# A change to a kernel

A Trainium2 kernel in raw Bass. Each change is traced through the code before it is run; then its result is given, and at the end why.

## The inputs

From the reference program:

~~~python
D_MODEL = 1024
BATCH = 1
SEQ = 512
DEPTH = 1
DEC_BATCH = 8
DEC_SEQ = 1
PAST_LEN = 2048
PAGE_SIZE = 128
HEAD_DIM = 64
CONV_W = D_MODEL // 2
CONV_K = 3
SB_HEADS = D_MODEL // 128
SB_W = SB_HEADS * HEAD_DIM
SB_BLOCK = 128
SB_BIAS_INIT = -6.0
DIL_GROUPS = ((128, 1), (512, 4), (2048, 16))
DIL_HEADS_PER_GROUP = D_MODEL // 256
DIL_HEADS = DIL_HEADS_PER_GROUP * len(DIL_GROUPS)
DIL_W = DIL_HEADS * HEAD_DIM
DIL_OUT = DIL_HEADS_PER_GROUP * HEAD_DIM
DIL_SPAN = 128
D_FF = 4 * D_MODEL
REL_BUCKETS = 32
REL_MAX_EXACT = 16
REL_MAX_DIST = 2048
N_BRANCH = 3
RMS_EPS = 1e-6
SPLIT_SIZES = (CONV_W,) * 3 + (SB_W,) * 3 + (DIL_W,) * 3 + (D_MODEL,) * N_BRANCH
N_IN = sum(SPLIT_SIZES)
SPLIT_POINTS = tuple(int(s) for s in np.cumsum(SPLIT_SIZES)[:-1])
kernel_name = "hybrid_conv_stickbreak_dilated_decoder_step"
~~~

The reference program's inputs, by name, type and shape:

~~~text
x_prompt: float32 [1, 512, 1024]
x_sample: float32 [8, 1, 1024]
cache_sb_k: float32 [1, 160, 128, 8, 64]
cache_sb_v: float32 [1, 160, 128, 8, 64]
cache_win128_k: float32 [1, 8, 128, 4, 64]
cache_win128_v: float32 [1, 8, 128, 4, 64]
cache_win512_k: float32 [1, 8, 512, 4, 64]
cache_win512_v: float32 [1, 8, 512, 4, 64]
cache_win2048_k: float32 [1, 8, 2048, 4, 64]
cache_win2048_v: float32 [1, 8, 2048, 4, 64]
state_conv: float32 [1, 8, 2, 512]
page_table: int32 [8, 16]
norm_mix_g: float32 [1, 1024]
w_in: float32 [1, 1024, 8448]
b_gate: float32 [1, 3, 1024]
conv_w: float32 [1, 3, 512]
w_branch_conv: float32 [1, 512, 1024]
w_branch_sb: float32 [1, 512, 1024]
b_sb: float32 [1, 8]
w_branch_dil: float32 [1, 256, 1024]
w_out: float32 [1, 1024, 1024]
norm_mlp_g: float32 [1, 1024]
w_mlp_up: float32 [1, 1024, 4096]
w_mlp_down: float32 [1, 4096, 1024]
rel_bias: float32 [32, 12]
norm_final_g: float32 [1024]
~~~

## The kernel

This version passes the check below. Parts that the changes do not touch are left out, as marked.

~~~python
import math
from contextlib import ExitStack
import numpy as np
import concourse.bass as bass
from concourse import mybir
F32 = mybir.dt.float32
F32R = mybir.dt.float32r
BF16 = mybir.dt.bfloat16
I32 = mybir.dt.int32
ALU = mybir.AluOpType
ACT = mybir.ActivationFunctionType
AX = mybir.AxisListType
P = 128
D = 1024
S = 512
NB = 8
TOK = S + NB
HALF = TOK // 2
KC = D // P
HD = 64
SBH = 8
DIL = ((128, 1), (512, 4), (2048, 16))
NG = 3
GH = 4
PAGES = 16
QB = S // P
# ... lines 27 to 30 left out
BW = 512
# ... lines 32 to 41 left out
        out.append(dict(kind=kind, tile=tile, src=src, col=col, nkc=nkc, jobs=jobs))
    def proj(kind, tile, col):
        unit(kind, tile, "w_in", col, KC, [(kind, 0, KC, "x", tile)])
    for kind, col, tiles in (("sq", SQ, 4), ("sk", SK, 4), ("sv", SV, 4), ("dq", DQ, 6), ("dk", DK, 6), ("dv", DV, 6)):
# ... lines 46 to 48 left out
        for kind, col in (("cc", CC), ("ch", CH), ("cb", CB)):
# ... lines 50 to 60 left out
    for half in range(2):
# ... lines 62 to 84 left out
GSEQ = (0, 4, 2, 3, 1, 5, 6)
# ... lines 86 to 88 left out
def gate_tiles(q):
    return q % 3, 2 + 2 * (q // 3)
U_GATE = [u for u in range(NUNITS) if gated(u) and UNITS[u]["tile"] % 2 == 0]
TICKS = []
_late = []
for _u, _unit in enumerate(UNITS[:U_END]):
    if _unit["kind"] == "sgate":
        if _unit["tile"] % 2 == 0:
            _q = _unit["tile"] // 2
# ... lines 98 to 101 left out
    if _unit["kind"] == "sdown" and _unit["tile"] % 2 == 0:
        for _j in range(7):
            TICKS.append((_u, ("prod", 0, KC // 2, None, _unit["tile"] // 2), _j, _j == 6))
    for _j, _job in enumerate(_unit["jobs"]):
        for _h in range(2):
# ... lines 107 to 110 left out
for _h in range(2):
# ... lines 112 to 115 left out
for _k, (_u, _job, _h, _l) in enumerate(TICKS):
    FIRST_TICK.setdefault(_u, _k)
    LAST_TICK[_u] = _k
# ... lines 119 to 125 stand in the diff
    return UNITS[u]["kind"] == "sdown"
def pair_of(u):
    return UNITS[u]["tile"] // 2
NPAIRS = SEVEN * KC // 2
# ... lines 130 to 154 stand in the diff
def pair_ticks(g):
    if g % (KC // 2):
# ... lines 157 to 162 left out
    for _after, _ticks in zip((SUMS_AFTER, HIGHS_AFTER, LOWS_AFTER, PLAIN_LOWS_AFTER), pair_ticks(_g)):
# ... lines 164 to 167 left out
for _n in range(2 * DFF // P):
    _t, _c, _h = _n // 2, place_of(_n // 2), _n % 2
# ... lines 170 to 184 left out
GATE_TICK = at("g0", 0, 0)
TANH = {}
for _k, (_u, _job, _h, _l) in enumerate(TICKS):
    if _job[0] in ("g0", "g1", "g2"):
        TANH[_job[0], _job[4], _h] = len(TANH) + 1
    elif _job[0] == "gprod" and _h in (4, 1, 5, 6):
# ... lines 191 to 196 stand in the diff
Y_TICK = END_TICK + KC + 3
Y_PARTS = (((0, 4), (4, 4)), ((0, 3), (3, 3), (6, 2)))
GBANKS = 3
RING = [f"G{i}" for i in range(GBANKS)]
BANK, PREV = [], []
# ... lines 202 to 205 left out
for _k in range(NT):
    _ring = RING if _k < UP_TICK else RING + ["S0", "S1", "Z"]
    _job = TICKS[_k][1]
# ... lines 209 to 306 left out
def make_plan():
    plan = [[] for _ in range(2 * NT)]
# ... lines 309 to 314 stand in the diff
        t_kv[2 * i] = t_kv[2 * i + 1] = t
    add(at("dq", 5) + 1, "qd_zero")
# ... lines 317 to 339 left out
    for g in range(NG):
        for r in range(2):
            add(at("dv", 5) + 1.5 + 2 * g + r, "dv_rows", 2 * g + r)
# ... lines 343 to 348 stand in the diff
        t = v_ticks[i // 2]
        add(t, "v_sum", i)
# ... lines 351 to 365 left out
    for q in range(LSTEPS // 2):
        t = l0 + 2 * q
        add(t, "l_scores", q)
        for m in (2 * q, 2 * q + 1):
# ... lines 370 to 373 left out
            add(t + 4, "l_sum", m)
            if m % QB == QB - 1:
                add(t + 4, "l_out", m // QB)
    t = l0 + LSTEPS
# ... lines 378 to 392 stand in the diff
    add(GATED_TICK - 0.5, "x_hi", 3)
    add(GATED_TICK - 0.5, "x_lo", 3)
    add(gate_tick(GPAIRS - 1, 6) + 1, "x_again")
# ... lines 396 to 409 left out
for _k in range(2 * NT):
# ... lines 411 to 414 left out
        elif _stage in ("l_scores", "l_stat", "l_mul"):
            for _e in range(2):
                use(f"S{_e}", _stage, _n, _e)
        elif _stage in ("sv_rows", "dv_rows", "p_turn", "l_turn", "v_red", "s_turn", "s_vd", "s_red"):
# ... lines 419 to 432 left out
NCV = _n
def decoder_step(nc, x, o):
    ctx = ExitStack()
    with ctx:
        def sem(name):
            return ctx.enter_context(nc.semaphore(name))
# ... lines 439 to 441 left out
        def place(name, shape, col, dt=F32):
            return nc.alloc_sbuf_tensor_at(name, shape, dt, offset=base + 4 * col)
        xh = place("xh", [P, KC, TOK], 0, F32R)
        xl = place("xl", [P, KC, TOK], 4160, F32R)
# ... lines 446 to 453 left out
        c0 = 15872 + (NCV + 7) // 8 * 8
        rstd = place("rstd", [P, TOK], c0)
# ... lines 456 to 459 left out
        R = c0 + 736 + 512
# ... lines 461 to 467 left out
        gmix, gmlp, gfin, bsb, bcol = vec("gmix"), vec("gmlp"), vec("gfin"), vec("bsb"), vec("bcol")
        bgate = vec("bgate").rearrange("p (b k) -> p b k", b=3)
# ... lines 470 to 473 left out
        xraw = place("xraw", [P, KC, TOK], R + 12928)
# ... lines 475 to 491 left out
        bias = place("bias", [P, GH, BW], R)
# ... lines 493 to 508 left out
        convu = place("convu", [P, 2, 2 + TOK], R + 30448)
        convy = place("convy", [P, 4, TOK], R + 7280)
        tg = [place("tg0", [P, 3, TOK], R + 4160), place("tg1", [P, 3, TOK], R + 5720),
              place("tg2", [P, 3, TOK], R), place("tg3", [P, 3, TOK], R + 1560)]
        binh = place("binh", [P, 10, TOK], R + 12944, F32R)
        binl = place("binl", [P, 10, TOK], R + 18144, F32R)
# ... lines 515 to 521 stand in the diff
        xd4 = place("xd4", [P, KC // 2, HALF], R + 7280)
# ... lines 523 to 533 stand in the diff
        aside = place("aside", [P, KC - MR, KC, P], 8320)
# ... lines 535 to 557 left out
        bank = {n: psum(n) for n in (*RING, "S0", "S1", "TR", "OU", "Z")}
# ... lines 559 to 563 left out
        w_hi, w_lo, w_lo_dve, made = sem("w_hi"), sem("w_lo"), sem("w_lo_dve"), sem("made")
        dve_took, tanh_made = sem("dve_took"), sem("tanh_made")
        written = {n: sem(f"written_{n}") for n in ("S0", "S1", "TR", "OU")}
        read = {n: sem(f"read_{n}") for n in ("S0", "S1", "TR", "OU", "Z")}
        act_done, dve_done, pool_done = sem("act_done"), sem("dve_done"), sem("pool_done")
        consts_made = sem("consts_made")
        xsq_made, xacc_made, xln_made, xroot_made = (
            sem(n) for n in ("xsq_made", "xacc_made", "xln_made", "xroot_made"))
        xh_made, xl_made = sem("xh_made"), sem("xl_made")
        kv_in = [sem(f"kv_in{i}") for i in range(KVS)]
        kv_used = sem("kv_used")
        qz_zero, qd_zero_made, qz_made, qd_made = sem("qz_zero"), sem("qd_zero_made"), sem("qz_made"), sem("qd_made")
        p_lnmade, p_wmade, p_amade = sem("p_lnmade"), sem("p_wmade"), sem("p_amade")
        bias_in = sem("bias_in")
        l_first_made, l_made, l_pmade = sem("l_first_made"), sem("l_made"), sem("l_pmade")
# ... lines 579 to 592 stand in the diff
        hn_hi, hn_lo = sem("hn_hi"), sem("hn_lo")
        hsum_made, hvar_made, hln_made, hroot_made = (sem(n) for n in ("hsum_made", "hvar_made", "hln_made", "hroot_made"))
        m_sq, t_made, hid_hi, hid_lo = (sem(n) for n in ("m_sq", "t_made", "hid_hi", "hid_lo"))
        shared_made = sem("shared_made")
        s_made, b_hi, b_lo_dve, b_lo_pool = (sem(n) for n in ("s_made", "b_hi", "b_lo_dve", "b_lo_pool"))
        aside_in = [sem(f"aside_in{i}") for i in range(KC - MR)]
        ysq_made, yg_made, yacc_made, ysum_made, yvar_made, yln_made, yroot_made, y_made = (
            sem(n) for n in ("ysq_made", "yg_made", "yacc_made", "ysum_made", "yvar_made", "yln_made", "yroot_made", "y_made"))
# ... lines 601 to 618 left out
        def half(h):
            return slice(h * HALF, (h + 1) * HALF)
        def plain(g, n):
            return U_PAIR[g] + (n == 2), slice(KC // 2 * (n > 0), KC // 2 * (n > 0) + KC // 2)
        def block_raw(g, j):
            if j in SUM_AT:
                return bsum[:, (4 * g + SUM_AT.index(j)) % NSB]
            u, rows = plain(g, PLAIN_AT.index(j))
            return raw(u)[0][:, rows]
        def block_low(g, j):
            if j in SUM_AT:
                return slow[:, (4 * g + SUM_AT.index(j)) % NSB]
            u, rows = plain(g, PLAIN_AT.index(j))
            return mlow[:, (u - U_MLP) % MR, rows]
        def block_high(g, j):
# ... lines 634 to 650 stand in the diff
                return xdh[:, i], xdl[:, i]
            rows, cols = slice(4 * (j in (4, 5)), 4 * (j in (4, 5)) + 4), half(int(j in (1, 5)))
            return xh[:, rows, cols], xl[:, rows, cols]
        def gate_part(t, b, h):
            return tg[t % 4][:, b, half(h)]
# ... lines 656 to 668 left out
        def full(name, t, h):
            c = place_of(t)
            if name == "B":
# ... lines 672 to 677 stand in the diff
            return (w_lo_dve if on_dve else w_lo), n
# ... lines 679 to 683 left out
        def await_bank(eng, *key):
            name, n = SPOT[key]
            eng.wait_ge(written[name], n + 1)
            return bank[name]
        def await_taken(eng, *key):
            name, n = SPOT[key]
            eng.wait_ge(read[name], n + 1)
        def of(sems, *key):
            return sems[SPOT[key][0]]
        def l_step(m):
            jp, sub, i = m // (2 * QB), m // QB % 2, m % QB
# ... lines 695 to 697 left out
        def in_order(a):
            return a.rearrange("q (p r) -> q p r", r=4)
# ... lines 700 to 705 left out
        def _(sp):
            def load_unit(u):
                unit = UNITS[u]
                if u >= U_ASIDE:
                    sp.wait_ge(made, at("prod", NPAIRS - 1, 6) + 1)
                elif u >= U_MLP + MR and seven(u - MR):
                    sp.wait_ge(made, at("prod", pair_of(u - MR), 6) + 1)
                elif u >= U_MLP + MR:
                    sp.wait_ge(*split(u - MR))
                elif u >= U_MLP:
                    sp.wait_ge(*took(at("yb", KC - 1)))
# ... lines 717 to 723 stand in the diff
                sp.dma_start(slot, x[unit["src"]][unit["col"]]).then_inc(landed, 16)
# ... lines 725 to 744 left out
            first = raw(0)[0]
# ... lines 746 to 813 left out
        def _(pool):
# ... lines 815 to 827 left out
            def split_lo(u):
# ... lines 829 to 835 left out
                nc.gpsimd.tensor_tensor(low(u), raw(u)[0], high(u).bitcast(F32), ALU.subtract).then_inc(w_lo, 1)
            def qd_zero(_):
                pool.wait_ge(xl_made, KC)
                nc.gpsimd.memset(qd[:], 0.0).then_inc(qd_zero_made, 1)
            def plain_low(g, i):
                j = PLAIN_AT[i]
                pool.wait_ge(b_hi, 7 * g + j + 1)
# ... lines 843 to 873 stand in the diff
                        split_lo(v)
# ... lines 875 to 882 left out
        def _(act):
            done = [0]
            def link(ins):
                done[0] += 1
                ins.then_inc(act_done, 1)
                act.wait_ge(act_done, done[0])
            def copy(out, in_, **kw):
                return nc.scalar.activation(out, in_, ACT.Copy, **kw)
# ... lines 891 to 932 left out
            for h in range(2):
                src = await_bank(act, "x_var", h)
                rough_root(rstd[:, half(h)], src, xln_made, xroot_made, h)
# ... lines 936 to 944 stand in the diff
                    if j == 0 and b == 0:
                        await_gate_parts(act, t)
# ... lines 947 to 959 stand in the diff
                    act.wait_ge(l_done, 2)
# ... lines 961 to 985 stand in the diff
                act.wait_ge(*took(at("sq", 3)))
                for e in range(2):
                    rows = slice(HD * e, HD * e + HD)
                    flat = qz[rows].rearrange("p b t c -> p (b t c)")
# ... lines 990 to 993 left out
            def qd_fill(_):
                act.wait_ge(qd_zero_made, 1)
                act.wait_ge(*took(at("dq", 5)))
                for e in range(2):
                    rows = slice(HD * e, HD * e + HD)
# ... lines 999 to 1011 left out
            def dv_rows(n):
# ... lines 1013 to 1067 left out
            def l_weights(m):
                jp, sub, i, blocks = l_step(m)
# ... lines 1070 to 1078 left out
            def l_out(n):
                jp, sub = n // 2, n % 2
# ... lines 1081 to 1088 left out
            def s_soft(_):
# ... lines 1090 to 1096 left out
            def s_vd(_):
                copy(vd[0:24, :], await_bank(act, "s_vd", 0)[0:24, 0:256]).then_inc(read["TR"], 1)
            def s_red(_):
                src = await_bank(act, "s_red", 0)
                copy(o_dT[:, :, S:TOK].rearrange("p t (q j) -> p q t j", q=2),
                     src[:, 0:16].rearrange("p (q t j) -> p q t j", q=2, t=2)).then_inc(read["TR"], 1)
            def branch_split(n):
                b, t = BRANCH_TILES[n]
# ... lines 1105 to 1111 stand in the diff
                if (b, t) == (2, 0):
                    act.wait_ge(kv_used, len(KV))
                    act.wait_ge(l_done, 2)
                    await_taken(act, "s_red", 0)
                src = (convy, o_sbT, o_dT)[b]
                copy(binh[:, n, :], src[:, t, :]).then_inc(bin_hi, 1)
            def mix_split(tile):
                act.wait_ge(mix_ready, 2 * tile + 2)
                copy(mixh[:, tile, :], macc[tile // 4][:, tile % 4, :], scale=0.5).then_inc(mix_hi, 1)
            def h_ready_tile(t):
                act.wait_ge(*took(at("out", t)))
                copy(xh[:, t, :], hT[:, t, :], scale=gmlp[:, t:t + 1]).then_inc(hn_hi, 1)
# ... lines 1124 to 1126 left out
                    act.wait_ge(hacc_made, t)
                nc.scalar.activation(h2[:], hT[:, t, :], ACT.Square).then_inc(h2_made, 1)
# ... lines 1129 to 1135 stand in the diff
                    rough_root(rstdb[:, half(h)], bank[("TR", "OU")[h]], hln_made, hroot_made, h)
            def hidden(k, t, h):
                n = 2 * t + h
                act.wait_ge(*took(k))
# ... lines 1140 to 1171 left out
            for k, (u, job, h, last) in enumerate(TICKS):
# ... lines 1173 to 1184 left out
                if job[0] in ("g0", "g1", "g2"):
                    gate(k, int(job[0][1]), tile, h)
                if job[0] == "gprod":
                    gate_seven(k, tile, h)
                    if k == gate_tick(GPAIRS - 1, 6):
                        nc.scalar.preload_act_table_set("natural_log_exp_and_others")
                for q, n in GHIGH_AFTER.get(k, []):
                    gate_hi(q, n)
                if job[0] == "yb" and h:
                    mix_split(tile)
                if job[0] == "up":
                    hidden(k, tile, h)
                for g, j in HIGHS_AFTER.get(k, []):
                    block_hi(g, j)
                if k >= END_TICK:
# ... lines 1200 to 1209 left out
        def _(dve):
            done = [0]
            def link(ins):
                done[0] += 1
                ins.then_inc(dve_done, 1)
                dve.wait_ge(dve_done, done[0])
            def tt(out, a, b, op):
                return nc.vector.tensor_tensor(out, a, b, op)
            def stt(out, a, scalar, b, op0, op1):
                return nc.vector.scalar_tensor_tensor(out, a, scalar, b, op0, op1)
# ... lines 1220 to 1263 left out
            inputs = dict(sq=sqT, sk=skT, sv=svT, dq=dqT, dk=dkT, dv=dvT)
# ... lines 1265 to 1285 left out
            def block_sum(g, i):
                even, odd = raw(U_PAIR[g]), raw(U_PAIR[g] + 1)
                top, end = slice(0, KC // 2), slice(KC // 2, KC)
# ... lines 1289 to 1301 left out
                else:
                    dve.wait_ge(s_made, 4 * g + 2)
                    a, b, op = even[0][:, end], block_raw(g, SUM_AT[1]), ALU.subtract
                tt(block_raw(g, SUM_AT[i]), a, b, op).then_inc(s_made, 1)
            def sum_low(g, i):
# ... lines 1307 to 1324 stand in the diff
                    hi, lo, full_ = xh[:, 0:4, half(1)], xl[:, 0:4, half(1)], xd1
                else:
# ... lines 1327 to 1382 stand in the diff
                    return
                src = bank[BANK[k]][:, 0:HALF]
                root = rstd[:, half(h)]
                if kind in inputs:
                    if kind == "dv" and tile == 0 and h == 0:
                        dve.wait_ge(sv_out, 16)
                        await_bank(dve, "sv_rows", QB - 1)
                    dve.wait_ge(made, k + 1)
# ... lines 1391 to 1433 stand in the diff
                    dve.wait_ge(made, k + 1)
                    m = macc[tile // 4][:, tile % 4, half(h)]
                    gate = tg[tile % 4][:, g, half(h)]
                    if kind == "yc":
                        stt(m, gate, 1.0, src, ALU.add, ALU.mult).then_inc(dve_took, 1)
# ... lines 1439 to 1447 stand in the diff
                            add.then_inc(mix_ready, 1)
                    if kind == "yb" and h:
                        dve.wait_ge(mix_hi, tile + 1)
                        stt(mixl[tile // 4][:, tile % 4, :], macc[tile // 4][:, tile % 4, :], 0.5, mixh[:, tile, :].bitcast(F32), ALU.mult,
                            ALU.subtract).then_inc(mix_lo, 1)
# ... lines 1453 to 1504 left out
                    nc.vector.tensor_scalar(hvar[:, 0, half(h)], bank[("TR", "OU")[h]][:, 0:HALF], 1.0 / D, EPS, ALU.mult,
                                            ALU.add).then_inc(hvar_made, 1)
# ... lines 1507 to 1521 left out
                nc.vector.tensor_scalar(yvar[:, 0, half(h)], bank[("TR", "OU")[h]][:, 0:HALF], 1.0 / D, EPS, ALU.mult,
                                        ALU.add).then_inc(yvar_made, 1)
# ... lines 1524 to 1635 left out
            def s_soft(_):
# ... lines 1637 to 1641 left out
            def s_vout(_):
# ... lines 1643 to 1647 left out
            def branch_split(n):
# ... lines 1649 to 1659 left out
            def h_low(t):
                dve.wait_ge(hn_hi, t + 1)
# ... lines 1662 to 1668 stand in the diff
                    if stage in stages:
                        stages[stage](n)
# ... lines 1671 to 1701 left out
        def _(pe):
# ... lines 1703 to 1729 left out
            def product(k, part, g, j):
# ... lines 1731 to 1740 left out
                for kc in range(part * KC // 4, (part + 1) * KC // 4):
# ... lines 1742 to 1745 left out
                    ah, al = split_of(name, t, h)
                    mm(out, wh, ah, kc == 0 and j < 4, False, skip_group_check=True)
                    mm(out, wh, al, False, False, skip_group_check=True)
                    ins = mm(out, wl, ah, False, kc == KC // 2 - 1, skip_group_check=True)
                if part:
                    ins.then_inc(made, 1)
# ... lines 1752 to 1760 stand in the diff
                        pe.wait_ge(g_copied, 3 * q + (2, 1, 5).index(j) + 1)
                    elif j == 6:
                        pe.wait_ge(*took(at("gprod", q, 1)))
                    else:
                        pe.wait_ge(*took(PREV[k]))
# ... lines 1766 to 1774 left out
            def project(k, part):
# ... lines 1776 to 1786 left out
                if part == 0:
# ... lines 1788 to 1793 left out
                    elif k >= UP_TICK:
                        pe.wait_ge(read[BANK[k]], len(USES[BANK[k]]))
                    if kind in ("ya", "yb", "yc"):
                        pe.wait_ge(bin_lo, dict(ya=4, yb=8, yc=10)[kind])
                out = bank[BANK[k]][:, 0:HALF]
                for kc in range(part * nkc // 2, (part + 1) * nkc // 2):
                    if k == OUT_TICK:
# ... lines 1801 to 1806 stand in the diff
                    ah = act_h[:, a0 + kc, half(h)]
                    al = mixl[kc // 4][:, kc % 4, half(h)] if what == "mixed" else act_l[:, a0 + kc, half(h)]
# ... lines 1809 to 1814 stand in the diff
                return slice(P * i, P * i + P)
            def rows_of(stage, n, srcs):
                dst = open_bank(pe, stage, n)
                for t, src in enumerate(srcs):
# ... lines 1819 to 1823 left out
            def dv_rows(n):
# ... lines 1825 to 1848 left out
            def p_scores(n):
# ... lines 1850 to 1853 left out
                for e in range(2):
                    t, rows = head((n + e) % SBH)
# ... lines 1856 to 2125 left out
        for kind in "kv":
# ... lines 2127 to 2132 left out
        for kind in "kv":
# ... lines 2134 to 2138 left out
    def in_order(a):
        part = a[:, 2:, 0:S]
        a[:, 2:, 0:S] = part.reshape(P, 4, 4, P).transpose(0, 1, 3, 2).reshape(part.shape)
        return a
# ... lines 2143 to 2151 left out
        for kind, a in (("k", dk), ("v", dv)):
# ... lines 2153 to 2171 left out
~~~

## The check

Each version is built for the chip and then run in the instruction-level simulator with its race detector on. The run must end, and the outputs must be finite and agree with the reference within bounds. A version can fail by a data race, a semaphore race, a deadlock, NaN or inf, wrong values, a read of memory that it has not written, or a refusal by the build. The simulator fills memory that was never written with NaN and refuses most reads of bytes that still belong to an earlier tile.

## Change 1, to the kernel above

~~~diff
--- before.py
+++ after.py
@@ -119,7 +119,7 @@
     AT[_job[0], _job[4], _h] = _k
 TOOK = []
 for _u, _job, _h, _l in TICKS:
-    TOOK.append((TOOK[-1] if TOOK else 0) + (_job[0] != "gprod" or _h in (4, 1, 5, 6)))
+    TOOK.append((TOOK[-1] if TOOK else 0) + (_job[0] not in ("g0", "g1", "g2") and (_job[0] != "gprod" or _h in (4, 1, 6))))
 def at(kind, tile, half=1):
     return AT[kind, tile, half]
 def seven(u):
@@ -130,25 +130,22 @@
 U_PAIR = [next(u for u in range(NUNITS) if seven(u) and pair_of(u) == g) for g in range(NPAIRS)]
 SUM_AT = (1, 2, 3, 5)
 PLAIN_AT = (0, 4, 6)
-G_SUMS = (0, 1, 3, 2)
-G_DVE = (2, 1)
-G_POOL = (0, 4, 3, 5, 6)
-G_HIGHS, G_SUM_RING = 6, 6
+G_DVE = (2, 3, 1, 5)
 def gate_tick(q, n):
     return at("gprod", q, GSEQ[n])
 GHIGH_AFTER, GSUM_AFTER, GLOW_DVE_AFTER, GLOW_POOL_AFTER = {}, {}, {}, {}
 for _q in range(GPAIRS):
     _f = gate_tick(_q, 0)
-    _next = gate_tick(_q, 1)
     if _q % 3:
         _k = [gate_tick(_q - 1, n) for n in range(7)]
-        _ticks = (_k[1:7] + [_next], [_k[1], _k[1], _k[3], _k[4]], [_k[4], _k[6]], [_k[1], _k[2], _k[4], _k[6], _next])
+        _k1 = gate_tick(_q, 1)
+        _ticks = (_k[1:5] + [_f, _k[6], _k1], [_k[1], _k[1], _k[2], _k[3]], [_k[4], _f, _k[5], _k1], [_k[1], _k[2], _k1])
     elif _q == 0:
-        _ticks = ([_f - 3] * 3 + [_f - 2] * 2 + [_f - 1, _next], [_f - 4, _f - 4, _f - 3, _f - 3], [_f - 2, _f - 1],
-                  [_f - 3, _f - 2, _f - 2, _f - 1, _next])
+        _ticks = ([_f - 3] * 3 + [_f - 2] * 2 + [_f - 1] * 2, [_f - 4, _f - 4, _f - 3, _f - 3], [_f - 2, _f - 2, _f - 1, _f - 1],
+                  [_f - 3, _f - 2, _f - 1])
     else:
-        _ticks = ([_f - 6, _f - 6, _f - 5, _f - 4, _f - 4, _f - 3, _next], [_f - 6, _f - 6, _f - 5, _f - 4], [_f - 4, _f - 2],
-                  [_f - 6, _f - 5, _f - 4, _f - 2, _next])
+        _ticks = ([_f - 7, _f - 6, _f - 5, _f - 4, _f - 4, _f - 3, _f - 2], [_f - 6, _f - 6, _f - 5, _f - 4],
+                  [_f - 3, _f - 2, _f - 1, _f], [_f - 6, _f - 5, _f - 2])
     for _after, _list in zip((GHIGH_AFTER, GSUM_AFTER, GLOW_DVE_AFTER, GLOW_POOL_AFTER), _ticks):
         for _n, _t in enumerate(_list):
             _after.setdefault(_t, []).append((_q, _n))
@@ -191,6 +188,7 @@
         _b, _t = gate_tiles(_job[4])
         TANH[f"g{_b}", _t + (_h in (1, 6)), int(_h in (1, 5))] = len(TANH) + 1
 GATED_TICK = gate_tick(0, 0)
+NORM_TICK = at("sk", 1, 0)
 OUT_TICK = at("out", 0, 0)
 UP_TICK = at("up", 0, 0)
 END_TICK = FIRST_TICK[U_END]
@@ -309,6 +307,10 @@
     def add(tick, stage, n=0):
         plan[int(2 * tick) + 1].append((stage, n))
     t_kv = {}
+    for n in range(KC):
+        add(NORM_TICK - 3 + n // 4, "norm", n)
+    for n in range(2 * KC):
+        add(NORM_TICK - 0.5 + n // KC, "norm_split", n)
     add(at("sq", 3) + 0.5, "qz")
     for i, t in enumerate(DK_TICK):
         add(t, "dk", i)
@@ -343,6 +345,7 @@
     add(at("dv", 5) + 1, "dvs")
     l0 = max(p_end + 1, at("dv", 5) + 2)
     v_ticks = [SCORE_TICK[-1]] + TILED_TICKS[-2:] + [l0 + 2 * q for q in range(LSTEPS // 2)]
+    v_ticks.append(v_ticks[-1] + 3)
     while len(v_ticks) < PAGES:
         v_ticks.append(v_ticks[-1] + 2.5)
     for i in range(2 * PAGES):
@@ -378,15 +381,14 @@
     add(t + 1, "l_stat", 0)
     add(t + 2, "l_power")
     add(t + 2, "l_stat", 1)
-    add(t + 6, "l_mul", 0)
-    add(t + 7, "l_mul", 1)
+    add(t + 4.5, "l_mul", 0)
+    add(t + 7.5, "l_mul", 1)
     t = at("cb", 3) + 2
     for n in range(len(BRANCH_TILES)):
         add(t + 0.5 * n if n < 4 else v_end + 4 + 0.5 * (n - 4) if n < 8 else max(v_end + 6, l0 + LSTEPS + 8) + 0.5 * (n - 8),
             "branch_split", n)
-    for n in range(2):
-        add(t + 2.5 * n, "x_odd", n)
-        add(t + 3 + n, "x_even", n)
+    for n in range(4):
+        add(t + 1.5 * n, "x_part", n)
     for n in range(3):
         add(v_end + 3 + 0.5 * n, "x_hi", n)
         add(v_end + 3 + 0.5 * n, "x_lo", n)
@@ -515,7 +517,6 @@
         mixh = place("mixh", [P, KC, TOK], R + 31664, F32R)
         mixl = [place("mixl0", [P, 4, TOK], R + 29584, F32R), place("mixl1", [P, 4, TOK], R + 27504, F32R)]
         macc = [place("macc0", [P, 4, TOK], R + 29584), place("macc1", [P, 4, TOK], R + 27504)]
-        mtmp = place("mtmp", [P, 2, HALF], R + 3120)
         xd1 = place("xd1", [P, KC // 2, HALF], R + 30448)
         xd2 = place("xd2", [P, KC // 2, HALF], R + 10400)
         xd3 = place("xd3", [P, KC // 2, HALF], R + 9360)
@@ -523,11 +524,9 @@
         xdh = place("xdh", [P, 3, KC // 2, HALF], R + 23344, F32R)
         xdl = place("xdl", [P, 3, KC // 2, HALF], R + 26464, F32R)
         ghigh = [place(f"ghigh{i}", [P, KC // 2, P], c, F32R) for i, c in enumerate(
-            (R + 3640, c0 + 736, R + 9360, R + 9872, R + 10384, R + 10896))]
-        gsum_at = (R + 7280, R + 7792, R + 8304, R + 8816, R + 33744, R + 34256)
-        gsum = [place(f"gsum{i}", [P, KC // 2, P], c) for i, c in enumerate(gsum_at)]
-        gslow = [place(f"gslow{i}", [P, KC // 2, P], c, F32R) for i, c in enumerate(gsum_at)]
-        glow = [place(f"glow{i}", [P, KC // 2, P], R + 11408 + 512 * i, F32R) for i in range(3)]
+            (R + 3640, c0, R + 9360, R + 9872, R + 10384, R + 10896, c0 + 736))]
+        glow = [place(f"glow{i}", [P, KC // 2, P], c, F32R) for i, c in enumerate(
+            (R + 7280, R + 7792, R + 8304, R + 8816, R + 11408, R + 11920, R + 12432))]
         hT = place("hT", [P, KC, TOK], R + 23344)
         mraw = place("mraw", [P, MR, KC, P], R)
         mlow = place("mlow", [P, MR, KC, P], R, F32R)
@@ -579,14 +578,15 @@
         l_less, l_power, l_share_made, l_done = sem("l_less"), sem("l_power"), sem("l_share_made"), sem("l_done")
         sk_out, sv_out, dk_out, dv_out, conv_out, conv_copy = (
             sem(n) for n in ("sk_out", "sv_out", "dk_out", "dv_out", "conv_out", "conv_copy"))
-        conv_made, cb_made = sem("conv_made"), sem("cb_made")
+        conv_made = sem("conv_made")
         s_raw_made, s_log_made, s_exp_made, s_soft_made, s_v_made = (
             sem(n) for n in ("s_raw_made", "s_log_made", "s_exp_made", "s_soft_made", "s_v_made"))
         dvs_made, oM_made = sem("dvs_made"), sem("oM_made")
         bgate_made = sem("bgate_made")
-        xd_odd, xd_even, xd_hi, xd_lo = (sem(n) for n in ("xd_odd", "xd_even", "xd_hi", "xd_lo"))
+        x_free, norm_made, norm_hi, norm_lo = (sem(n) for n in ("x_free", "norm_made", "norm_hi", "norm_lo"))
+        xd_made, xd_hi, xd_lo = (sem(n) for n in ("xd_made", "xd_hi", "xd_lo"))
         g_summed, g_hi, g_lo_dve, g_lo_pool = (sem(n) for n in ("g_summed", "g_hi", "g_lo_dve", "g_lo_pool"))
-        g_copied, g_scaled = sem("g_copied"), sem("g_scaled")
+        g_copied = sem("g_copied")
         bin_hi, bin_lo = sem("bin_hi"), sem("bin_lo")
         mix_ready, mix_hi, mix_lo = sem("mix_ready"), sem("mix_hi"), sem("mix_lo")
         xa_in, h2_made, hacc_made = (sem(n) for n in ("xa_in", "h2_made", "hacc_made"))
@@ -634,17 +634,17 @@
             return bhigh[:, (7 * g + j) % NHB]
         def gate_plain(q, n):
             return U_GATE[q] + (n == 2), slice(KC // 2 * (n > 0), KC // 2 * (n > 0) + KC // 2)
+        def gate_sum_bank(i):
+            return bank[("S0", "S1", "OU", "Z")[i]][:].rearrange("p (k c) -> p k c", k=KC // 2)
         def gate_raw(q, j):
             if j in SUM_AT:
-                return gsum[(4 * q + SUM_AT.index(j)) % G_SUM_RING][:]
+                return gate_sum_bank(SUM_AT.index(j))
             u, rows = gate_plain(q, PLAIN_AT.index(j))
             return raw(u)[0][:, rows]
         def gate_low(q, j):
-            if j in SUM_AT:
-                return gslow[(4 * q + SUM_AT.index(j)) % G_SUM_RING][:]
-            return glow[PLAIN_AT.index(j)][:]
+            return glow[GSEQ.index(j)][:]
         def gate_high(q, j):
-            return ghigh[(7 * q + GSEQ.index(j)) % G_HIGHS][:]
+            return ghigh[GSEQ.index(j)][:]
         def gate_act(j):
             if j in (2, 3, 6):
                 i = (6, 2, 3).index(j)
@@ -672,6 +672,12 @@
                 return b12[:, c] if t // KC < SEVEN and c < KC // 2 and h else bank[("TR", "OU")[h]][:, 0:HALF]
             return t1[:, c] if name == "T1" else tn[:, int(name[1]) - 2, t % 2]
         def took(k):
+            kind, tile, h = TICKS[k][1][0], TICKS[k][1][4], TICKS[k][2]
+            if kind in ("g0", "g1", "g2"):
+                return tanh_made, TANH[kind, tile, h]
+            if kind == "gprod" and h == 5:
+                b, t = gate_tiles(tile)
+                return tanh_made, TANH[f"g{b}", t, 1]
             return dve_took, TOOK[k]
         def split(u):
             on_dve, n = LO[u]
@@ -717,7 +723,7 @@
                 elif u >= WR and gated(u - WR):
                     q, odd = UNITS[u - WR]["tile"] // 2, UNITS[u - WR]["tile"] % 2
                     sp.wait_ge(g_summed, 4 * q + 4)
-                    sp.wait_ge(g_lo_pool, 5 * q + (5 if odd else 2))
+                    sp.wait_ge(g_lo_pool, 3 * q + (3 if odd else 2))
                 elif u >= WR:
                     sp.wait_ge(*split(u - WR))
                 slot, landed, _ = raw(u)
@@ -843,31 +849,17 @@
                 pool.wait_ge(s_made, 4 * g + (3, 4, 4)[i])
                 nc.gpsimd.tensor_tensor(block_low(g, j), block_raw(g, j), block_high(g, j).bitcast(F32),
                                         ALU.subtract).then_inc(b_lo_pool, 1)
-            def x_odd(n):
-                ends = [(xh[:, 4 * n:4 * n + 4, half(1)], xl[:, 4 * n:4 * n + 4, half(1)]),
-                        (xh[:, 0:4, half(n == 1)], xl[:, 0:4, half(n == 1)])]
-                (ah, al), (bh, bl) = [[a.bitcast(F32) for a in part] for part in ends]
-                out = (xd1, xd3)[n][:]
-                if n == 0:
-                    pool.wait_ge(xl_made, KC)
-                    pool.wait_ge(conv_made, 4)
-                else:
-                    pool.wait_ge(l_done, 2)
-                for i, (a, b, op) in enumerate(((ah, bh, ALU.subtract), (out, al, ALU.add), (out, bl, ALU.subtract))):
-                    if i:
-                        pool.wait_ge(xd_odd, 3 * n + i)
-                    nc.gpsimd.tensor_tensor(out, a, b, op).then_inc(xd_odd, 1)
             def gate_low_pool(q, n):
-                j = G_POOL[n]
+                j = PLAIN_AT[n]
                 if q == 0 and n == 0:
                     pool.wait_ge(xd_lo, 3)
                     await_taken(pool, "s_red", 0)
                 pool.wait_ge(g_hi, 7 * q + GSEQ.index(j) + 1)
-                if j in PLAIN_AT and q:
+                if q:
                     pool.wait_ge(made, at("gprod", q - 1, j) + 1)
                 nc.gpsimd.tensor_tensor(gate_low(q, j), gate_raw(q, j), gate_high(q, j).bitcast(F32),
                                         ALU.subtract).then_inc(g_lo_pool, 1)
-            stages = dict(qd_zero=qd_zero, x_odd=x_odd)
+            stages = dict(qd_zero=qd_zero)
             for k, (u, job, h, last) in enumerate(TICKS):
                 for v in SPLIT_AFTER.get(k, []):
                     if not LO[v][0]:
@@ -936,9 +928,11 @@
             def gate(k, g, t, h):
                 if k == GATE_TICK:
                     act.wait_ge(bgate_made, 1)
-                act.wait_ge(*took(k))
-                part = tg[t % 4][:, g, half(h)]
-                nc.scalar.activation(part, part, ACT.Tanh, scale=0.5, bias=bgate[:, g, t:t + 1]).then_inc(tanh_made, 1)
+                    act.wait_ge(dv_out, 16)
+                    await_taken(act, "dv_rows", 2 * NG - 1)
+                act.wait_ge(made, k + 1)
+                nc.scalar.activation(tg[t % 4][:, g, half(h)], bank[BANK[k]][:, 0:HALF], ACT.Tanh, scale=0.5,
+                                     bias=bgate[:, g, t:t + 1]).then_inc(tanh_made, 1)
             def gate_seven(k, q, j):
                 b, t = gate_tiles(q)
                 if j in (0, 2, 1):
@@ -947,13 +941,13 @@
                     act.wait_ge(made, k + 1)
                     copy(gate_part(t + (j > 0), b, j % 2), bank[BANK[k]][:, 0:HALF]).then_inc(g_copied, 1)
                 if j not in (0, 2, 3):
-                    if j == 5:
-                        act.wait_ge(*took(k))
-                    else:
-                        act.wait_ge(g_scaled, 3 * q + (4, 1, 6).index(j) + 1)
                     tile, h = t + (j in (1, 6)), int(j in (1, 5))
                     part = gate_part(tile, b, h)
-                    nc.scalar.activation(part, part, ACT.Tanh, scale=0.5, bias=bgate[:, b, tile:tile + 1]).then_inc(tanh_made, 1)
+                    if j == 5:
+                        act.wait_ge(made, k + 1)
+                    else:
+                        act.wait_ge(*took(k))
+                    nc.scalar.activation(part, bank[BANK[k]][:, 0:HALF] if j == 5 else part, ACT.Tanh, scale=0.5, bias=bgate[:, b, tile:tile + 1]).then_inc(tanh_made, 1)
             def gate_hi(q, n):
                 j = GSEQ[n]
                 if q == 0 and n == 0:
@@ -961,25 +955,28 @@
                     act.wait_ge(s_v_made, 1)
                     act.wait_ge(xd_lo, 3)
                 if j in SUM_AT:
-                    act.wait_ge(g_summed, 4 * q + G_SUMS.index(SUM_AT.index(j)) + 1)
+                    act.wait_ge(g_summed, 4 * q + SUM_AT.index(j) + 1)
                 else:
                     act.wait_ge(*raw(gate_plain(q, PLAIN_AT.index(j))[0])[1:])
-                m = 7 * q + n - G_HIGHS
-                if m >= 0:
-                    act.wait_ge(made, gate_tick(m // 7, m % 7) + 1)
+                if q:
+                    act.wait_ge(made, at("gprod", q - 1, j) + 1)
                 copy(gate_high(q, j), gate_raw(q, j)).then_inc(g_hi, 1)
+            def norm_split(n):
+                h, kc = n // KC, n % KC
+                act.wait_ge(norm_made, kc + 1)
+                if kc < KC - 1:
+                    act.wait_ge(x_free, (KC - 1) * h + kc + 1)
+                else:
+                    act.wait_ge(made, NORM_TICK + h + 1)
+                copy(xh[:, kc, half(h)], xraw[:, kc, half(h)]).then_inc(norm_hi, 1)
             def x_hi(n):
                 if n == 3:
                     act.wait_ge(made, GATED_TICK)
-                    act.wait_ge(xd_odd, 6)
-                    act.wait_ge(xd_even, 4)
+                    act.wait_ge(xd_made, 10)
                     copy(xh[:, 0:4, half(1)], xd1[:]).then_inc(xd_hi, 1)
                     return
                 act.wait_ge(kv_used, len(KV))
-                if n == 1:
-                    act.wait_ge(xd_odd, 6)
-                else:
-                    act.wait_ge(xd_even, 2 + n)
+                act.wait_ge(xd_made, (5, 8, 10)[n])
                 copy(xdh[:, (1, 2, 0)[n]], (xd2, xd3, xd4)[n][:]).then_inc(xd_hi, 1)
             def qz_fill(_):
                 act.wait_ge(qz_zero, 3)
@@ -1105,7 +1102,7 @@
                 if n == 0:
                     await_bank(act, "l_sum", GH - 1)
                     act.wait_ge(dk_out, 16)
-                    act.wait_ge(cb_made, 8)
+                    act.wait_ge(*took(at("cb", 3)))
                 if (b, t) == (1, 0):
                     await_taken(act, "p_sum", QB - 1)
                     await_taken(act, "v_red", 1)
@@ -1129,7 +1126,7 @@
             stages = dict(qz=qz_fill, qd=qd_fill, sv_rows=sv_rows, dv_rows=dv_rows, dvs=dvs_fill, p_weights=p_weights,
                           p_exp=p_exp, p_turn=p_turn, p_sum=p_sum, v_red=v_red, l_weights=l_weights,
                           l_turn=l_turn, l_out=l_out, l_power=l_powers, s_soft=s_soft, s_turn=s_turn, s_vd=s_vd,
-                          s_red=s_red, branch_split=branch_split, x_hi=x_hi)
+                          s_red=s_red, branch_split=branch_split, x_hi=x_hi, norm_split=norm_split)
             def mlp_root(_):
                 for h in range(2):
                     act.wait_ge(hsum_made, h + 1)
@@ -1307,18 +1304,41 @@
                 j = SUM_AT[i]
                 dve.wait_ge(b_hi, 7 * g + j + 1)
                 tt(block_low(g, j), block_raw(g, j), block_high(g, j).bitcast(F32), ALU.subtract).then_inc(b_lo_dve, 1)
-            def x_even(n):
-                part = slice(4, 8), half(1 - n)
-                out, less = (xd2, xd4)[n][:], (xd1, xd2)[n][:]
+            def norm(kc):
+                if kc == 0:
+                    dve.wait_ge(xsq_made, KC)
+                    dve.wait_ge(xh_made, KC)
+                dve.wait_ge(xl_made, KC)
+                stt(xraw[:, kc, :], xraw[:, kc, :], gmix[:, kc:kc + 1], rstd[:], ALU.mult, ALU.mult).then_inc(norm_made, 1)
+            def norm_split(n):
+                h, kc = n // KC, n % KC
+                dve.wait_ge(norm_hi, n + 1)
+                tt(xl[:, kc, half(h)], xraw[:, kc, half(h)], xh[:, kc, half(h)].bitcast(F32), ALU.subtract).then_inc(norm_lo, 1)
+            def x_part(n):
+                def quarter(k, h):
+                    return [a[:, 4 * k:4 * k + 4, half(h)].bitcast(F32) for a in (xh, xl)]
+                out = (xd1, xd2, xd3, xd4)[n][:]
+                at_first = (0, 3, 5, 8)[n]
                 if n == 0:
-                    dve.wait_ge(xd_odd, 3)
-                dve.wait_ge(xl_made, KC)
-                if n:
-                    dve.wait_ge(xd_even, 2)
+                    dve.wait_ge(norm_lo, 2 * KC)
+                    dve.wait_ge(conv_made, 4)
+                elif n == 1:
+                    dve.wait_ge(l_done, 2)
+                elif n == 3:
                     dve.wait_ge(bin_hi, 2)
-                tt(out, xh[:, part[0], part[1]].bitcast(F32), less, ALU.subtract).then_inc(xd_even, 1)
-                dve.wait_ge(xd_even, 2 * n + 1)
-                tt(out, out, xl[:, part[0], part[1]].bitcast(F32), ALU.add).then_inc(xd_even, 1)
+                    dve.wait_ge(bin_lo, 2)
+                ah, al = quarter(n > 0, n < 3)
+                if n in (0, 2):
+                    bh, bl = quarter(0, n == 2)
+                    steps = ((ah, bh, ALU.subtract), (out, al, ALU.add), (out, bl, ALU.subtract))
+                else:
+                    less = (xd1, xd2)[n == 3][:]
+                    dve.wait_ge(xd_made, 5 if n == 3 else 3)
+                    steps = ((ah, less, ALU.subtract), (out, al, ALU.add))
+                for i, (a, b, op) in enumerate(steps):
+                    if i:
+                        dve.wait_ge(xd_made, at_first + i)
+                    tt(out, a, b, op).then_inc(xd_made, 1)
             def x_lo(n):
                 dve.wait_ge(xd_hi, n + 1)
                 if n == 3:
@@ -1327,56 +1347,52 @@
                     i = (1, 2, 0)[n]
                     hi, lo, full_ = xdh[:, i], xdl[:, i], (xd2, xd3, xd4)[n]
                 tt(lo, full_[:], hi.bitcast(F32), ALU.subtract).then_inc(xd_lo, 1)
-            def gate_sum(q, n):
-                i = G_SUMS[n]
+            def gate_sum(q, i):
                 even, odd = raw(U_GATE[q]), raw(U_GATE[q] + 1)
                 top, end = slice(0, KC // 2), slice(KC // 2, KC)
+                if i == 0:
+                    dve.wait_ge(*even[1:])
+                    dve.wait_ge(*odd[1:])
+                if q == 0 and i == 0:
+                    for n in range(2):
+                        for jp in range(2):
+                            await_taken(dve, "l_mul", jp, n)
+                    await_taken(dve, "l_sum", GH - 1)
+                    dve.wait_ge(oM_made, 3)
+                if q:
+                    dve.wait_ge(g_lo_dve, 4 * q)
+                if i in (1, 3):
+                    dve.wait_ge(g_summed, 4 * q + i)
+                a, b, op = ((odd[0][:, top], odd[0][:, end], ALU.add), (gate_sum_bank(0), even[0][:, top], ALU.subtract),
+                            (even[0][:, top], odd[0][:, top], ALU.subtract), (even[0][:, end], gate_sum_bank(1), ALU.subtract))[i]
+                tt(gate_sum_bank(i), a, b, op).then_inc(g_summed, 1)
+            def gate_low_dve(q, n):
+                j = G_DVE[n]
                 if q == 0 and n == 0:
                     dve.wait_ge(xd_lo, 3)
-                    dve.wait_ge(bin_lo, 4)
-                if n == 0:
-                    dve.wait_ge(*even[1:])
-                    dve.wait_ge(*odd[1:])
-                if q == 1 and n == 0:
-                    dve.wait_ge(bin_hi, 9)
-                m = 4 * q + i - G_SUM_RING
-                if m >= 0:
-                    dve.wait_ge(made, at("gprod", m // 4, SUM_AT[m % 4]) + 1)
-                if n:
-                    dve.wait_ge(g_summed, 4 * q + n)
-                first, second = gate_raw(q, SUM_AT[0]), gate_raw(q, SUM_AT[1])
-                a, b, op = ((odd[0][:, top], odd[0][:, end], ALU.add), (first, even[0][:, top], ALU.subtract),
-                            (even[0][:, top], odd[0][:, top], ALU.subtract), (even[0][:, end], second, ALU.subtract))[i]
-                tt(gate_raw(q, SUM_AT[i]), a, b, op).then_inc(g_summed, 1)
-            def gate_low_dve(q, n):
-                j = G_DVE[n]
+                    await_taken(dve, "s_red", 0)
                 dve.wait_ge(g_hi, 7 * q + GSEQ.index(j) + 1)
+                if q:
+                    dve.wait_ge(made, at("gprod", q - 1, j) + 1)
                 tt(gate_low(q, j), gate_raw(q, j), gate_high(q, j).bitcast(F32), ALU.subtract).then_inc(g_lo_dve, 1)
             def take_gate(k, q, j):
-                if j not in (4, 1, 5, 6):
+                if j not in (4, 1, 6):
                     return
                 b, t = gate_tiles(q)
-                h = int(j in (1, 5))
-                dst, root = gate_part(t + (j in (1, 6)), b, h), rstd[:, half(h)]
-                src = bank[BANK[k]][:, 0:HALF]
+                dst = gate_part(t + (j != 4), b, int(j == 1))
+                src = bank[BANK[at("gprod", q, 3) if j == 1 else k]][:, 0:HALF]
                 if b == 0 and j == 4:
                     await_gate_parts(dve, t)
-                if j != 5:
-                    dve.wait_ge(g_copied, 3 * q + (4, 6, 1).index(j) + 1)
+                dve.wait_ge(g_copied, 3 * q + (4, 6, 1).index(j) + 1)
                 dve.wait_ge(made, k + 1)
-                if j == 5:
-                    tt(dst, src, root, ALU.mult).then_inc(dve_took, 1)
-                    return
-                if j == 1:
-                    src = bank[BANK[at("gprod", q, 3)]][:, 0:HALF]
                 tt(dst, src, dst, ALU.add).then_inc(dve_took, 1)
-                dve.wait_ge(*took(k))
-                tt(dst, dst, root, ALU.mult).then_inc(g_scaled, 1)
             def take(k):
                 u, job, h, last = TICKS[k]
                 kind, tile = job[0], job[4]
                 if kind == "gprod":
                     take_gate(k, tile, h)
+                    return
+                if kind in ("g0", "g1", "g2"):
                     return
                 if kind == "prod":
                     take_product(k, tile, h)
@@ -1391,43 +1407,35 @@
                     if kind in ("dq", "dk", "dv") and tile >= 2:
                         n = HALF if h == 0 else S - HALF
                         dst = by_residue(inputs[kind][:, tile, 0:S])[:, h * HALF // 4:(h * HALF + n) // 4, :]
-                        rows = [in_order(a[:, 0:n]) for a in (src, root)]
+                        move = nc.vector.tensor_copy(dst, in_order(src[:, 0:n]))
                         if h == 0:
-                            tt(dst, *rows, ALU.mult).then_inc(dve_took, 1)
+                            move.then_inc(dve_took, 1)
                         else:
-                            link(tt(dst, *rows, ALU.mult))
-                            tt(inputs[kind][:, tile, S:TOK], src[:, n:HALF], root[:, n:HALF], ALU.mult).then_inc(dve_took, 1)
+                            link(move)
+                            nc.vector.tensor_copy(inputs[kind][:, tile, S:TOK], src[:, n:HALF]).then_inc(dve_took, 1)
+                    elif k < NORM_TICK + 2:
+                        tt(inputs[kind][:, tile, half(h)], src, root, ALU.mult).then_inc(dve_took, 1)
                     else:
-                        tt(inputs[kind][:, tile, half(h)], src, root, ALU.mult).then_inc(dve_took, 1)
+                        nc.vector.tensor_copy(inputs[kind][:, tile, half(h)], src).then_inc(dve_took, 1)
                 elif kind == "cc":
                     if tile == 0 and h == 0:
                         dve.wait_ge(kv_used, NK)
                         link(nc.vector.memset(convu[:, :, 0:2], 0.0))
                     dve.wait_ge(made, k + 1)
-                    tt(convu[:, tile % 2, 2 + h * HALF:2 + h * HALF + HALF], src, root, ALU.mult).then_inc(dve_took, 1)
+                    nc.vector.tensor_copy(convu[:, tile % 2, 2 + h * HALF:2 + h * HALF + HALF], src).then_inc(dve_took, 1)
                 elif kind == "ch":
                     dve.wait_ge(*took(at("cc", tile, h)))
                     dve.wait_ge(made, k + 1)
                     u_half = convu[:, tile % 2, 2 + h * HALF:2 + h * HALF + HALF]
                     tt(u_half, u_half, src, ALU.mult).then_inc(dve_took, 1)
-                    dve.wait_ge(*took(k))
-                    link(tt(u_half, u_half, root, ALU.mult))
                     if h:
+                        dve.wait_ge(*took(k))
                         convolve(tile)
                 elif kind == "cb":
                     dve.wait_ge(conv_made, tile + 1)
                     dve.wait_ge(made, k + 1)
                     y = convy[:, tile, half(h)]
                     tt(y, y, src, ALU.mult).then_inc(dve_took, 1)
-                    dve.wait_ge(*took(k))
-                    tt(y, y, root, ALU.mult).then_inc(cb_made, 1)
-                elif kind in ("g0", "g1", "g2"):
-                    if k == GATE_TICK:
-                        dve.wait_ge(dv_out, 16)
-                        await_bank(dve, "dv_rows", 2 * NG - 1)
-                        dve.wait_ge(dvs_made, 1)
-                    dve.wait_ge(made, k + 1)
-                    tt(tg[tile % 4][:, int(kind[1]), half(h)], src, root, ALU.mult).then_inc(dve_took, 1)
                 elif kind in ("ya", "yb", "yc"):
                     g = ("ya", "yb", "yc").index(kind)
                     dve.wait_ge(tanh_made, TANH[f"g{g}", tile, h])
@@ -1439,9 +1447,14 @@
                     else:
                         if g == 0:
                             dve.wait_ge(*took(at("yc", tile, h)))
-                        stt(mtmp[:, h], gate, 1.0, src, ALU.add, ALU.mult).then_inc(dve_took, 1)
+                        if tile == 0 and g == 0 and h == 0:
+                            await_taken(dve, "s_red", 0)
+                        elif g or h == 0:
+                            dve.wait_ge(mix_ready, 2 * tile + (g and h))
+                        mtmp = bank["TR"][:, 0:HALF]
+                        stt(mtmp, gate, 1.0, src, ALU.add, ALU.mult).then_inc(dve_took, 1)
                         dve.wait_ge(*took(k))
-                        add = tt(m, m, mtmp[:, h], ALU.add)
+                        add = tt(m, m, mtmp, ALU.add)
                         if g == 0:
                             link(add)
                         else:
@@ -1662,7 +1675,8 @@
                 stt(xl[:, t, :], hT[:, t, :], gmlp[:, t:t + 1], xh[:, t, :].bitcast(F32), ALU.mult,
                     ALU.subtract).then_inc(hn_lo, 1)
             stages = dict(p_scan=p_scan, p_turn=p_turn, l_logits=l_logits, l_stat=l_stat, l_mul=l_mul, v_out=v_out, s_log=s_log,
-                          s_soft=s_soft, s_vout=s_vout, branch_split=branch_split, x_even=x_even, x_lo=x_lo)
+                          s_soft=s_soft, s_vout=s_vout, branch_split=branch_split, norm=norm, norm_split=norm_split,
+                          x_part=x_part, x_lo=x_lo)
             for k, (u, job, h, last) in enumerate(TICKS):
                 tile = job[4]
                 for stage, n in PLAN[2 * k]:
@@ -1752,9 +1766,9 @@
             def gate_product(k, part, q, j):
                 if part == 0:
                     if j in G_DVE:
-                        pe.wait_ge(g_lo_dve, 2 * q + G_DVE.index(j) + 1)
+                        pe.wait_ge(g_lo_dve, 4 * q + G_DVE.index(j) + 1)
                     else:
-                        pe.wait_ge(g_lo_pool, 5 * q + G_POOL.index(j) + 1)
+                        pe.wait_ge(g_lo_pool, 3 * q + PLAIN_AT.index(j) + 1)
                     if q == 0 and j in (1, 2, 3, 6):
                         pe.wait_ge(xd_lo, (2, 3, 6, 1).index(j) + 1)
                     if j in (2, 1, 5):
@@ -1801,6 +1815,8 @@
                         pe.wait_ge(mix_lo, kc + 1)
                     elif k == UP_TICK:
                         pe.wait_ge(hn_lo, kc + 1)
+                    elif k in (NORM_TICK + 2, NORM_TICK + 3):
+                        pe.wait_ge(norm_lo, KC * h + kc + 1)
                     elif kind == "down" and tile % KC == 0:
                         pe.wait_ge(hid_lo, LOW_N["B", tile + kc, h])
                     wh, wl = high(u)[:, k0 + kc, :], low(u)[:, k0 + kc, :]
@@ -1809,6 +1825,8 @@
                     mm(out, wh, ah, kc == 0, False)
                     mm(out, wh, al, False, False)
                     ins = mm(out, wl, ah, False, kc == nkc - 1)
+                    if k in (NORM_TICK, NORM_TICK + 1) and kc < KC - 1:
+                        ins.then_inc(x_free, 1)
                 if part:
                     ins.then_inc(made, 1)
             def tokens(i):
~~~

### Trace

1. The hunks, in order.
 - Ticks: `TOOK` no longer counts g0–g2 or gprod j=5. `G_SUMS`, `G_POOL` and the rings go; `G_DVE = (2, 3, 1, 5)`; the four gate schedules are rewritten.
 - Plan: `NORM_TICK`; stages norm, norm_split and x_part replace x_odd/x_even; `v_ticks` and l_mul are shifted.
 - Layout: `mtmp` removed; `ghigh` has 7 slots (slot 1 at `c0`, slot 6 at `c0 + 736`); `glow` has 7 slots; gate sums move to banks S0, S1, OU, Z.
 - Semaphores: cb_made, xd_odd, xd_even and g_scaled go; x_free, norm_*, xd_made come. `took` returns `tanh_made` for g0–g2 and j=5.
 - SP: slot reuse waits on `3 * q`.
 - Pool: x_odd removed; `gate_low_pool` takes only PLAIN_AT.
 - ACT: the tanh of g0–g2 and of j=5 reads PSUM directly; `gate_hi` waits on the previous pair; norm_split added.
 - DVE: norm, norm_split, x_part, gate_sum, gate_low_dve, takes without root, `mtmp` in bank TR.
 - PE: new low counts, norm_lo waits, x_free increments.

2. Layout. `rstd` is 520 columns at `c0`; ghigh[1] takes 512 of them. Does a reader of `rstd` remain? The changed takes use `root` only for `k < NORM_TICK + 2`, and `norm` reads it earlier still. `gate_hi(0, 0)` first waits `xd_lo` 3, which DVE raises after those reads. ghigh[6] ends at c0+1248 = R. glow[3] ends at R+9328, below ghigh[2] at R+9360; glow[6] ends at R+12944, where `binh` starts. glow[2] and glow[3] lie on convy tiles 2–3; their DVE writer follows DVE's branch_split reads in program order. No overlap among the new tiles is left open.

3. Operands. `gate_sum` i=1 reads bank S0 and an SBUF slice and writes S1; i=3 reads S1 and writes Z. `stt(mtmp, gate, 1.0, src, ...)` has one PSUM input, and `tt(m, m, mtmp, ALU.add)` also one. The Trainium skill (PSUM page) allows VectorE one PSUM tensor input and 4-byte writes, so these are legal. Pool reads only raw SBUF slices now, since `PLAIN_AT` excludes the sums; GpSimd may not read PSUM, and it does not.

4. mtmp reuse. From tile 1 on, for g=0, h=0 the wait is `mix_ready` 2*tile; for g=1, h=1 it is 2*tile+1. The g=0 adds pass through `link`, and the g=1 adds raise `mix_ready`. Tile 1: ya h0 waits 2, raised by tile 0's yb halves; yb h1 waits 3, raised by yb h0. This closes if ya and yb alternate per tile; the unit list that settles it is left out.

5. Norm. norm_split h=0 on ACT waits x_free 1..7, then `made` NORM_TICK+1 for kc=7; h=1 waits 8..14, then NORM_TICK+2. PE raises 7 per tick for kc 0..6 in two ticks, 14 in all. DVE raises norm_lo 16 times; PE at NORM_TICK+2 waits 1..8 and at NORM_TICK+3 waits 9..16. The counts agree.
 x_part increments 3+2+3+2 = 10, with at_first 0, 3, 5, 8; x_hi waits 5, 8, 10 agree.

6. Gate schedule, pair 0: highs at _f-3 ×3, _f-2 ×2, _f-1 ×2, in order of n. DVE lows at _f-2, _f-2, _f-1, _f-1, in order of n. Highs up to index 4 (j=1) are issued by _f-2 and j=5 by _f-1, so nothing is missing: g_hi reaches 7 and g_lo_dve 4.

7. Pair 1 (q % 3 = 1), with `_k[n] = gate_tick(0, n)`. Highs: `_k[1:5] + [_f, _k[6], _k1]`. So n=0..3 fall at _k[1].._k[4], n=4 (j=1) at _f, n=5 (j=5) at _k[6], n=6 at _k1. `_f` is gate_tick(1, 0), the first product of the next pair, which follows _k[6], the last of pair 0. Hence n=5 is issued before n=4. The old list `_k[1:7] + [_next]` was ascending.
 DVE lows: `[_k[4], _f, _k[5], _k1]` for G_DVE = (2, 3, 1, 5): j=2 at _k[4], j=3 at _f, j=1 at _k[5], j=5 at _k1. So j=1 comes before j=3, and before the high of j=1 itself. Nothing sorts the lists; the loop only appends `(_q, _n)` under `_t`.

8. Does DVE's low for j=1 get its count? At _k[5] `gate_low_dve(1, 2)` runs `dve.wait_ge(g_hi, 7 * q + GSEQ.index(j) + 1)` with q=1 and GSEQ.index(1) = 4: g_hi ≥ 12. ACT has issued 7 highs of pair 0 and n=0..3 of pair 1 by _k[4]: 11. At _k[5] it issues no high of pair 1. The twelfth is n=5 at _k[6].

9. Can ACT reach that copy? In ACT's tick loop `gate_seven(k, tile, h)` comes before `for q, n in GHIGH_AFTER.get(k, [])`. At k=_k[6], j=6: the branch `if j not in (0, 2, 3)` runs `act.wait_ge(*took(k))`. `took` redirects only j=5, so this is dve_took ≥ TOOK[_k[6]], which counts j=6. That increment comes from DVE's `take_gate` at _k[6], `tt(dst, src, dst, ALU.add).then_inc(dve_took, 1)`.
 DVE issues it after the work of tick _k[5], so it stands behind the wait for g_hi 12. DVE waits for ACT's copy at _k[6]; ACT waits for DVE's take at _k[6]. No other engine raises g_hi or dve_took. This is a cycle.
 The tail of DVE's tick loop is left out; the cycle needs the low list of tick k to be emitted before the take of tick k+1, as the name `GLOW_DVE_AFTER` and a per-k loop imply.

10. If the order were otherwise, is it harmless? No: low j=1 would pass on n=5's increment and read ghigh[4] before its own copy, while PE's wait for j=3 at `4 * q + 2` would be met by j=1's low. That would be a data or semaphore race. Either way the version fails.

11. Another place: `gate_sum(2, 0)` at gate_tick(1, 1) waits g_lo_dve 8, and the eighth low, n=3 of pair 1, falls on the same tick. The order inside that tick is left out, and the place comes after step 9.

12. Ranking. The first fault met is pair 1's out-of-order schedule: DVE at _k[5] needs g_hi 12 while ACT cannot pass dve_took of _k[6]. It does not depend on timing. The races of step 10 would apply only with an unusual hidden order. The layout, norm and operand changes close. The forecast is a hang when the second gated pair is prepared.

Verdict before the run: it deadlocks (chance of passing: 6 in 100).

### Result

The version failed with a data race.

~~~text
PsumBankConflict: PSUM bank conflict (core 0): DVE READ(S1) and the earlier Activation READ(S1) both use PSUM bank 4, partitions 0-31, and nothing orders them: the earlier instruction is Activation instruction #386 and engine DVE is only synchronized with Activation instructions through #382.
Prior Instruction I-5561 : ACT Activation wait:S[g_summed]>=2 out=[dt.float32r@ghigh2_129_set:[[512, 128], [1, 512]]] in=[dt.float32@S1_set:[[512, 128], [1, 512]], 0, 1, 0] func=ActivationFunctionType.Copy  update:S[g_hi]++1
Current Instruction I-7867 : DVE TensorTensor wait:S[g_summed]>=3 out=[dt.float32@Z_set:[[512, 128], [1, 512]]] in=[dt.float32@wraw_51_set+512:[[3072, 128], [1, 512]], dt.float32@S1_set:[[512, 128], [1, 512]]] op=AluOpType.subtract  update:S[g_summed]++1
~~~

## Trying a fix

DVE's read of S1 and ACT's earlier read of S1 share bank 4, with no order between them. The output ghigh2 and the wait g_summed>=2 identify ACT's `gate_hi(0, 2)`, j=2. The output Z and the wait g_summed>=3 identify DVE's `gate_sum(0, 3)`. Sum 1 raises g_summed to 2 and frees the copy, sum 2 raises it to 3 and frees sum 3; DVE never waits for the copy. Moving the gate sums into PSUM through `gate_sum_bank` set this off: the Trainium skill's PSUM page counts two engines' reads of one bank as a collision. Sum 3 must follow g_hi 7*q+3. A later ACT wait could instead depend on a sum scheduled a tick afterwards. S0 needs nothing: sum 1 precedes ACT's j=1 copy through the j=2 wait.

~~~diff
--- before.py
+++ after.py
@@ -1362,4 +1362,6 @@
                 if q:
                     dve.wait_ge(g_lo_dve, 4 * q)
+                if i == 3:
+                    dve.wait_ge(g_hi, 7 * q + GSEQ.index(SUM_AT[1]) + 1)
                 if i in (1, 3):
                     dve.wait_ge(g_summed, 4 * q + i)
~~~

The new wait puts ACT's S1 copy before sum 3 in every pair. That copy needs only g_summed 4*q+2, already supplied by sum 1, so the wait closes no direct cycle; in pair 0 the copy had already run. In later pairs it is scheduled no later than sum 3. The main risk is a hidden fault in the left-out tick order, notably the deadlock forecast for pair 1; the ascending pattern of the new lists suggests that products of neighbouring pairs interleave. Chance of passing: 77 in 100.

The patched version deadlocked.

~~~text
DeadlockException: Deadlock detected!
simulate(): machine quiescent with 7 timeline(s) still parked — deadlock:
  Core 0: DVE waits for an instruction of its own.
  Core 0: DVE is stuck at I-7929 (TensorTensor, kernel.py:1214): g_lo_dve (Sem192) is 7 and must be >= 8. DVE I-7935 (TensorTensor, kernel.py:1214) would add 1, but comes 4 instructions after this wait, on the same engine; 28 more instructions would add to it.
  Core 0: PL is stuck at I-4425 (TensorTensor, kernel.py:842): w_hi (Sem123) is 48 and must be >= 49. ACT I-5658 (Activation, kernel.py:882) would add 1, but comes 14 instructions after I-5635, where ACT is stuck; 87 more instructions would add to it.
[cut]
~~~

### A second try, on top of the first

The first fault is gone and one that it hid shows, at the place step 11 left open. DVE needs g_lo_dve 8, which is 4*q for q=2: the wait of `gate_sum(2, 0)`. The count is 7; the eighth increment is `gate_low_dve(1, 3)`, j=5, four instructions later on DVE. After change 1 both stand at gate_tick(1, 1), and the message shows the sum first. Pool's line is likely a consequence. The wait is too wide: sum i overwrites one bank, so it needs only the low that read that bank. Sum 0 needs j=1, count 7; sums 1 and 2 need 5 and 6; sum 3 needs 8, one or more ticks later. A wait per bank corrects all pairs without rewriting the schedule. ACT's copies stay covered, since each low follows its own high.

~~~diff
--- before.py
+++ after.py
@@ -1361,5 +1361,5 @@
                     dve.wait_ge(oM_made, 3)
                 if q:
-                    dve.wait_ge(g_lo_dve, 4 * q)
+                    dve.wait_ge(g_lo_dve, 4 * (q - 1) + G_DVE.index(SUM_AT[i]) + 1)
                 if i == 3:
                     dve.wait_ge(g_hi, 7 * q + GSEQ.index(SUM_AT[1]) + 1)
~~~

At gate_tick(1, 1) sum 0 needs 7 and sum 1 needs 5, both already present; low n=3 then follows before sum 3 needs 8. Sum reads on DVE stay ordered by the g_summed waits. The same margin holds for every neighbouring pair. What remains is risk in code not reached before, such as the mtmp reuse in bank TR or the raw-slot ring, whose unit order is left out. These look consistent, so a pass is more likely than not. Chance of passing: 77 in 100.

The patched version passed the check.

The passing run confirms both patches together; no run tested the second wait alone, and the patched version was not run on a chip. They cure the faults. Sum 3 gives up its overlap with ACT's S1 copy; the PSUM sums and the schedule stay. "DVE never waits for the copy" is false: `gate_low_dve` does, after sum 3. "needs only g_summed 4*q+2" omits `made` for later pairs and pair 0's earlier waits. "The same margin holds for every neighbouring pair" is too broad: pair 0's lows are all placed before `gate_tick(0, 0)`, so pair 1's sums have a wider margin. From pair 3 on, the pairs with q % 3 equal to 0 count back from `_f` over ticks whose order is left out, and for them only the passing run speaks.

## Why change 1 failed

The deciding rule, in the first message and on the Trainium skill's PSUM page: two engines may not use one bank and quadrant at once, reads against reads included. Before the change the sums lay in SBUF (`gsum`), where this rule does not apply.

The second fault's rule: an engine that waits for an increment which its own later instruction supplies never gets there.

A run on a chip could be harmed: where such an ACT read and DVE read overlapped on trn2, they were measured to raise `PSUM_COLLISION` and to return mostly wrong data.

The trace in hindsight. Step 3 met the place and stopped at legality: "`gate_sum` i=1 reads bank S0 and an SBUF slice and writes S1; i=3 reads S1 and writes Z." No step asked which other engine reads S1. Step 6 listed the copies but not the sums. Step 12's statement that the operand changes close is therefore false, and so is its claim that the first fault met is in pair 1: the first fault reported is in pair 0, in those operands.

Steps 7 to 9 assumed that `_f` follows `_k[6]`. The line building those ticks is left out, yet step 7 stated it as fact. The patched version keeps that schedule and passes, so the claimed cycle is not real. The lists ascend if `_f` lies between `_k[4]` and `_k[5]`, which is likely the real order. Step 10's fallback race rests on the same reading.

Step 2 misplaces one tile: glow[2] starts at R+8304 and `convy` tile 1 ends at R+8320, so glow[2] lies on tiles 1 and 2, not only on tiles 2–3. No fault came of it.

Step 11 held the real deadlock: the right sum, count and tick, left open for want of the order inside the tick. The second run showed the sum first. The forecast of a deadlock was thus right only for a fault that the bank conflict hid, and by another route than the one it named.

To carry over. When a change moves an intermediate from SBUF to PSUM, list every access to each bank, reads and writes alike, and find what orders each pair from different engines on one quadrant, because even two reads by ACT and DVE can collide although neither writes. Then check that no engine waits for a count that its own later instruction supplies.
